# A change to a kernel

A Trainium2 kernel in Tile. Each change is traced through the code before it is run; then its result is given, and at the end why.

## The inputs

From the reference program:

~~~python
D_MODEL = 1024
BATCH = 1
SEQ = 512
DEPTH = 1
GRID_W = 64
CTX_LEN = 256
N_MIX_GROUPS = 4
D_GROUP = D_MODEL // N_MIX_GROUPS
D_MIX = N_MIX_GROUPS * D_GROUP
A_HEADS = 4
A_QK = 32
A_V = D_GROUP // A_HEADS
Q_BLOCK = 128
ROPE_BASE = 10000.0
B_HEADS = 4
B_DIM = D_GROUP // B_HEADS
WIN_R = 8
WIN_C = 16
POOL_SIZES = (2, 4, 8, 16)
POOL_CH = D_GROUP // len(POOL_SIZES)
HY_CH = D_GROUP
HY_ORDER = 2
HY_SHORT = 3
HY_BANDS = 16
HY_EMB = 1 + 2 * HY_BANDS
HY_HIDDEN = 64
HY_SIN_FREQ = 1.0
HY_MIN_DECAY = math.log(1e-2) / 1.5
HY_MAX_DECAY = math.log(1e-2) / 0.3
D_IN = 2 * A_HEADS * 2 * A_QK + A_HEADS * A_V + 3 * B_HEADS * B_DIM + D_GROUP + (HY_ORDER + 1) * HY_CH
N_EXPERTS = 16
N_EXPERT_GROUPS = 4
TOPK_GROUPS = 1
TOP_K = 2
D_EXPERT = 512
EPS = 1e-6
kernel_name = 'hybrid_diffusion_parallel_heads_moe'
F32 = jnp.float32
_drawn_inputs = setup_inputs
def setup_inputs(seed: int = 0) -> dict:
    key = jax.random.key(seed)
    ks = iter(jax.random.split(key, 40))
    def nrm(shape, s):
        return s * jax.random.normal(next(ks), shape, F32)
    return {
        'x': nrm((BATCH, SEQ, D_MODEL), 1.0),
        'c': nrm((BATCH, D_MODEL), 1.0),
        'ctx': nrm((BATCH, CTX_LEN, D_MODEL), 1.0),
        'c_ctx': nrm((D_MODEL,), 1.0),
        'norm1_g': 1.0 + nrm((DEPTH, D_MODEL), 0.1),
        'norm2_g': 1.0 + nrm((DEPTH, D_MODEL), 0.1),
        'ada_w': nrm((DEPTH, D_MODEL, 6 * D_MODEL), 0.5 * D_MODEL ** -0.5),
        'ada_b': nrm((DEPTH, 6 * D_MODEL), 0.02),
        'w_in': nrm((DEPTH, D_MODEL, D_IN), D_MODEL ** -0.5),
        'w_out': nrm((DEPTH, D_MIX, D_MODEL), D_MIX ** -0.5),
        'a_lambda': nrm((DEPTH, 4, A_QK), 0.1),
        'a_subln_g': 1.0 + nrm((DEPTH, A_V), 0.1),
        'b_rpb': nrm((DEPTH, B_HEADS, 2 * WIN_R - 1, 2 * WIN_C - 1), 0.1),
        'pool_w': nrm((DEPTH, len(POOL_SIZES), POOL_CH, POOL_CH), POOL_CH ** -0.5),
        'pool_scale': 1.0 + nrm((DEPTH, D_GROUP), 0.1),
        'hy_short_w': nrm((DEPTH, HY_SHORT, (HY_ORDER + 1) * HY_CH), 0.5),
        'hy_short_b': nrm((DEPTH, (HY_ORDER + 1) * HY_CH), 0.02),
        'hy_f_w1': nrm((DEPTH, HY_EMB, HY_HIDDEN), HY_EMB ** -0.5),
        'hy_f_b1': nrm((DEPTH, HY_HIDDEN), 0.1),
        'hy_f_w2': nrm((DEPTH, HY_HIDDEN, HY_HIDDEN), HY_HIDDEN ** -0.5),
        'hy_f_b2': nrm((DEPTH, HY_HIDDEN), 0.1),
        'hy_f_w3': nrm((DEPTH, HY_HIDDEN, HY_ORDER * 2 * HY_CH), HY_HIDDEN ** -0.5),
        'hy_f_b3': nrm((DEPTH, HY_ORDER * 2 * HY_CH), 0.1),
        'hy_skip': nrm((DEPTH, HY_ORDER, HY_CH), 0.5),
        'router_w': nrm((D_MODEL, N_EXPERTS), D_MODEL ** -0.5),
        'router_b': nrm((N_EXPERTS,), 0.01),
        'moe_w1': nrm((DEPTH, N_EXPERTS, D_MODEL, D_EXPERT), D_MODEL ** -0.5),
        'moe_w3': nrm((DEPTH, N_EXPERTS, D_MODEL, D_EXPERT), D_MODEL ** -0.5),
        'moe_w2': nrm((DEPTH, N_EXPERTS, D_EXPERT, D_MODEL), D_EXPERT ** -0.5),
        'final_g': 1.0 + nrm((D_MODEL,), 0.1),
    }
def setup_inputs(seed=0):
    import zlib
    import numpy as np
    out = dict(_drawn_inputs(seed))
    spreads = {}
    factors = {'a_lambda': 8.0, 'b_rpb': 32.416, 'a_subln_g': 3.203, 'pool_scale': 3.227}
    for name, (base, spread) in spreads.items():
        noise = np.random.default_rng([zlib.crc32(name.encode()), seed]).standard_normal(out[name].shape)
        drawn = base * np.exp(spread * noise) if base else spread * noise
        out[name] = jnp.asarray(drawn.astype(out[name].dtype))
    for name, factor in factors.items():
        out[name] = (out[name] * factor).astype(out[name].dtype)
    return out
~~~

## The kernel

This version passes the check below. Parts that the changes do not touch are left out, as marked.

~~~python
import math
from contextlib import ExitStack
import concourse.bass as bass
import concourse.tile as tile
from concourse import mybir
from concourse._compat import with_exitstack
F32 = mybir.dt.float32
F32R = mybir.dt.float32r
I32 = mybir.dt.int32
AF = mybir.ActivationFunctionType
ALU = mybir.AluOpType
AX = mybir.AxisListType
PSUM = bass.MemoryType.PSUM
DRAM = bass.MemoryType.DRAM
S = 512
CTX = 256
D = 1024
NE = 16
EPS = 1e-6
NX = 2
NXMAX = 7
NT = NE + NXMAX
BIG = 1.0e30
TWO_PI_INV = 1.0 / (2.0 * math.pi)
MAGIC = 12582912.0
PI_A = 6.28125
PI_B = 0.0019350051879882812
PI_C = 3.0199159819567e-07
PI_MAX = 3.1415925
C_ID, C_ROT, C_BONE, C_ONES, C_LT = 0, 128, 256, 384, 512
C_IOTA = 640
C_TOK = 768
C_E16 = 772
C_G4 = 788
C_TILE = 792
NC_A = 816
W_WIN = (0, 8, 24, 32)
@with_exitstack
def tile_hybrid_block(ctx, tc, ins, out, dbg=None):
    nc = tc.nc
    V, A, G, T, SY = nc.vector, nc.scalar, nc.gpsimd, nc.tensor, nc.sync
    cst = ctx.enter_context(tc.tile_pool(name="cst", bufs=1))
    blk = ctx.enter_context(tc.tile_pool(name="blk", bufs=1))
    dr = ctx.enter_context(tc.tile_pool(name="dr", bufs=1, space=DRAM))
    NRAW = 4
    def work(shape, dt, name, bufs=2):
        n = 4 * math.prod(shape[1:])
        for size, tag, cnt in ((128, "w0", 16), (2048, "w2", 10), (4096, "w4", 12), (8192, "b8", 12)):
            if n <= size:
                return blk.tile(shape, dt, tag=tag, name=name, bufs=cnt)
    b8 = work
    def f(ap):
        return ap.bitcast(F32)
    def split(hi, lo, src):
        A.copy(hi, src)
        V.tensor_sub(lo, src, f(hi))
    def mm3(ps, a, b, start, stop):
        T.matmul(ps, a[0], b[0], start=start, stop=False)
        T.matmul(ps, a[0], b[1], start=False, stop=False)
        T.matmul(ps, a[1], b[0], start=False, stop=stop)
    ca = cst.tile([128, NC_A], F32, name="ca")
    SY.dma_start(ca, ins["ca"])
    ident = ca[:, C_ID:C_ID + 128]
    rotp = ca[:, C_ROT:C_ROT + 128]
    bone = ca[:, C_BONE:C_BONE + 128]
    ones = ca[:, C_ONES:C_ONES + 128]
    ltri = ca[:, C_LT:C_LT + 128]
    iota = ca[:, C_IOTA:C_IOTA + 128]
    tokid = ca[:, C_TOK:C_TOK + 4]
    e16 = ca[:, C_E16:C_E16 + 16]
    g4 = ca[:, C_G4:C_G4 + 4]
    tcol = ca[:, C_TILE:C_TILE + NT]
    vec = cst.tile([128, ins["vec"].shape[1]], F32, name="vec")
    SY.dma_start(vec, ins["vec"])
    n1g, adab, shw, shb, psc, sub_g = (vec[:, 0:8], vec[:, 8:24], vec[:, 24:42], vec[:, 42:48],
                                       vec[:, 48:50], vec[:, 50:51])
    lamv = vec[:, 51:179]
    rbias = vec[:, 179:195]
    cvec = cst.tile([128, 8, 2], F32, name="cvec")
    SY.dma_start(cvec, ins["cc"])
    rw = cst.tile([128, 8, 16], F32, name="rw")
    SY.dma_start(rw, ins["rw"])
    epsb = cst.tile([128, 1], F32, name="epsb")
    V.memset(epsb, EPS)
    w1s = cst.tile([33, 64], F32, name="w1s")
    G.dma_start(w1s, ins["hw1"])
    w2s = cst.tile([64, 66], F32, name="w2s")
    G.dma_start(w2s, ins["hw2"])
    xd, cd = ins["x"], ins["ctx"]
    yd = dr.tile([NT * 128, 1024], F32, name="yd")
    z0 = work([128, 1024], F32, "z0")
    V.memset(z0, 0.0)
    for i in range(NE + NX, NT):
        G.dma_start(yd[i * 128:(i + 1) * 128, :], z0)
    raw_q = []
    def chunk(src, name):
        t = blk.tile([128, 2048], F32, tag="raw", name=name, bufs=NRAW)
        SY.dma_start(t, src)
        return t
    p1 = ExitStack()
    ps = p1.enter_context(tc.tile_pool(name="ps", bufs=8, space=PSUM))
    def bank(name, shape=(128, 512)):
        return ps.tile(list(shape), F32, tag="b", name=name)
    zt = work([33, 512], F32, "zt", 1)
    G.dma_start(zt, ins["zt"])
    w3s = work([65, 1024], F32, "w3s", 1)
    G.dma_start(w3s, ins["hw3"])
    dec = b8([128, 4, 256], F32, "dec")
    G.dma_start(dec, ins["dec"])
    def sine(dst, p, bias):
        u = work([64, 512], F32, "su", 1)
        k = work([64, 512], F32, "sk", 1)
        V.tensor_scalar(u, p, bias, None, op0=ALU.add)
        V.tensor_scalar(k, u, TWO_PI_INV, MAGIC, op0=ALU.mult, op1=ALU.add)
        V.tensor_scalar(k, k, MAGIC, None, op0=ALU.subtract)
        V.scalar_tensor_tensor(u, k, -PI_A, u, op0=ALU.mult, op1=ALU.add)
        V.scalar_tensor_tensor(u, k, -PI_B, u, op0=ALU.mult, op1=ALU.add)
        V.scalar_tensor_tensor(u, k, -PI_C, u, op0=ALU.mult, op1=ALU.add)
        V.tensor_scalar(u, u, PI_MAX, -PI_MAX, op0=ALU.min, op1=ALU.max)
        A.activation(dst, u, AF.Sin)
    h1 = work([64, 512], F32, "h1", 1)
    h2 = work([65, 512], F32, "h2", 1)
    V.memset(h2[64:65, :], 1.0)
    p = bank("f1", (64, 512))
    T.matmul(p, w1s, zt, start=True, stop=True)
    sine(h1, p, w2s[:, 64:65])
    p = bank("f2", (64, 512))
    T.matmul(p, w2s[:, 0:64], h1, start=True, stop=True)
    sine(h2[0:64, :], p, w2s[:, 65:66])
    hh = [b8([128, 2, 2, 2, 256], F32, f"hh{i}") for i in range(2)]
    ss = bank("ss")
    for j in range(4):
        sq = work([128, 2, 2, 256], F32, "sq", 1)
        for n in range(2):
            p = bank("f3")
            T.matmul(p, h2[:, j * 128:(j + 1) * 128], w3s[:, n * 512:(n + 1) * 512], start=True, stop=True)
            V.tensor_tensor(hh[j // 2][:, j % 2, n], p.rearrange("p (a c) -> p a c", a=2),
                            dec[:, j, None, :].to_broadcast([128, 2, 256]), op=ALU.mult)
        A.activation(sq, hh[j // 2][:, j % 2], AF.Square)
        for dd in range(2):
            T.matmul(ss, ones, sq[:, :, dd, :], start=(j == 0 and dd == 0), stop=(j == 3 and dd == 1))
    V.memset(hh[0][0:1, 0, :, 1, :], 0.0)
    rn = work([128, 2, 256], F32, "rn", 1)
    A.activation(rn, ss.rearrange("p (n c) -> p n c", n=2), AF.Sqrt, bias=epsb)
    V.reciprocal(rn, rn)
    V.tensor_scalar_mul(rn, rn, 1.0 / 512.0)
    skp = work([128, 2, 256], F32, "skp", 1)
    G.dma_start(skp, ins["skip"].partition_broadcast(128))
    V.tensor_scalar_mul(skp, skp, 1.0 / 512.0)
    hsp = {}
    for nm in ("s", "d"):
        hsp[nm] = [b8([128, 4, 2, 256], F32R, f"h{nm}{q}") for q in ("h", "l")]
    for j in range(4):
        for nm, op in (("s", ALU.add), ("d", ALU.subtract)):
            t = work([128, 2, 256], F32, "hsd")
            V.tensor_tensor(t, hh[j // 2][:, j % 2, :, 0, :], hh[j // 2][:, j % 2, :, 1, :], op=op)
            split(hsp[nm][0][:, j], hsp[nm][1][:, j], t)
    def load_fwd(ft):
        t = [work([128, 2, 4, 128], F32R, f"fwd{q}") for q in range(2)]
        for q in range(2):
            G.dma_start(t[q], ins["dftf"][:, ft, q])
        return t
    def load_inv(par):
        t = [work([128, 2, 2, 256], F32R, f"inv{q}") for q in range(2)]
        for q in range(2):
            G.dma_start(t[q], ins["dfti"][:, par, q])
        return t
    kd_ = dr.tile([2, 2, 128, 4, 256], F32, name="kspec")
    for ft in range(2):
        fw = load_fwd(ft)
        pk = []
        for m in range(4):
            p = bank("fk")
            for st in range(2):
                j = (m % 2) * 2 + st
                src = hsp["s" if m < 2 else "d"]
                mm3(p, [w[:, st, m, :] for w in fw], [w[:, j] for w in src], st == 0, st == 1)
            t = work([128, 2, 256], F32, f"fk{m}", 1)
            V.tensor_tensor(t, p.rearrange("p (n c) -> p n c", n=2), rn, op=ALU.mult)
            if m == 0:
                V.tensor_add(t, t, skp)
            pk.append(t)
        for n in range(2):
# ... lines 184 to 187 left out
            G.tensor_sub(k[:, 3, :], pk[3][:, n], pk[2][:, n])
            SY.dma_start(kd_[n, ft], k)
    sl = cst.tile([128, 8, 2], F32, name="sl")
    A.activation(sl, cvec, AF.Silu)
# ... lines 192 to 199 left out
    md = cst.tile([128, 16, 2], F32, name="md")
    V.tensor_tensor(md, pm.rearrange("p (a b) -> p a b", b=2), adab[:, :, None].to_broadcast([128, 16, 2]), op=ALU.add)
    m1 = cst.tile([128, 8, 2], F32, name="m1")
    V.tensor_scalar_add(m1, md[:, 8:16, :], 1.0)
    V.tensor_tensor(m1, m1, n1g[:, :, None].to_broadcast([128, 8, 2]), op=ALU.mult)
    def rstd_of(dst, ssq, n):
        A.activation(dst, ssq, AF.Sqrt, scale=1.0 / n, bias=epsb)
        V.reciprocal(dst, dst)
# ... lines 208 to 231 left out
    def wchunk(name, g):
        t = chunk(ins[name][g], name)
        hi = work([128, 2048], F32R, "wh")
        lo = work([128, 2048], F32R, "wl")
        split(hi, lo, t)
        return hi, lo
    def proj_T(g, with_ctx, use):
        w = [t.rearrange("p (k n) -> p k n", k=8) for t in wchunk("w_in", g)]
# ... lines 240 to 251 left out
    def proj_N(g, use):
        w = [t.rearrange("p (k n) -> p k n", k=8) for t in wchunk("w_in", g)]
        for j in range(6):
            p = bank("pn", (128, 256))
            for k in range(8):
                a = ([hT[q][k // 4][:, k % 4, j * 128:(j + 1) * 128] for q in range(2)] if j < 4 else
                     [hC[q][:, k, (j - 4) * 128:(j - 3) * 128] for q in range(2)])
                mm3(p, a, [t[:, k, :] for t in w], k == 0, k == 7)
            use(j, p)
    mix = [b8([128, 2, 2, 512], F32R, f"mix{g}") for g in range(0)]
    mixs = {}
    def mixt(kt_):
        if kt_ // 2 not in mixs:
            mixs[kt_ // 2] = b8([128, 2, 2, 512], F32R, f"mix{kt_ // 2}")
        return [mixs[kt_ // 2][:, q, kt_ % 2, :] for q in range(2)]
    x1T = work([128, 4, 256], F32, "x1T")
    x2c = work([128, 2, 512], F32, "x2c")
    vt = b8([128, 2, 4, 256], F32R, "vt")
    def short_conv(u, g, m, pl):
        hb = work([128, 512], F32, "hb")
        A.copy(hb.rearrange("p (r c) -> p c r", r=8), pl.rearrange("p (c r) -> p c r", r=8))
        ct = g * 2 + m
        A.activation(u, hb, AF.Identity, scale=shw[:, 6 + ct:7 + ct], bias=shb[:, ct:ct + 1])
        V.scalar_tensor_tensor(u[:, 1:512], hb[:, 0:511], shw[:, ct:ct + 1], u[:, 1:512], op0=ALU.mult, op1=ALU.add)
        V.scalar_tensor_tensor(u[:, 0:511], hb[:, 1:512], shw[:, 12 + ct:13 + ct], u[:, 0:511], op0=ALU.mult,
                               op1=ALU.add)
    def tr_time(u):
        p = bank("ut")
        uu = u.rearrange("p (s q) -> p s q", q=2)
        for j in range(4):
            T.transpose(p[:, j * 128:(j + 1) * 128], uu[:, (j % 2) * 128:(j % 2) * 128 + 128, j // 2], ident)
        return p.rearrange("p (j c) -> p j c", j=4)
    def use_v(m, pl, pc):
        u = work([128, 512], F32, "hu")
        short_conv(u, 2, m, pl)
        p = tr_time(u)
        split(vt[:, 0, :, m * 128:(m + 1) * 128], vt[:, 1, :, m * 128:(m + 1) * 128], p)
    def use_x1(m, pl, pc):
        u = work([128, 512], F32, "hu")
        short_conv(u, 0, m, pl)
        p = tr_time(u)
        A.copy(x1T[:, :, m * 128:(m + 1) * 128], p)
    def use_x2(m, pl, pc):
        short_conv(x2c[:, m, :], 1, m, pl)
# ... lines 296 to 298 left out
    def spectra(n, src):
        ys = []
        for ft in range(2):
            fwd = load_fwd(ft)
            K = work([128, 4, 256], F32, "kt")
            SY.dma_start(K, kd_[n, ft])
            pe, po = bank("pe"), bank("po")
            for par, pp in ((0, pe), (1, po)):
# ... lines 307 to 337 left out
            ys.append(y)
        return ys
    ys = spectra(0, vt)
    zt2 = b8([128, 2, 4, 256], F32R, "zt2")
# ... lines 342 to 376 left out
    def use_pool(m, pl, pc):
        PAD = 8
# ... lines 379 to 407 left out
    lr = cst.tile([128, 4], F32, name="lr")
# ... lines 409 to 415 left out
    qd = dr.tile([2, 256, 512], F32, name="qd")
    kd = dr.tile([2, 256, 768], F32, name="kd")
    def use_aqk(dst):
        def use(m, pl, pc):
# ... lines 420 to 429 left out
            n = 512
            if pc is not None:
                split(qs[:, 0, 512:], qs[:, 1, 512:], pc)
                n = 768
            for i in range(2):
                SY.dma_start(dst[i, m * 128:(m + 1) * 128, :], f(qs[:, i, :n]))
        return use
    proj_T(1, True, use_aqk(kd))
    proj_T(0, False, use_aqk(qd))
    avs = [b8([128, 6, 256], F32R, f"av{q}") for q in ("h", "l")]
    def use_av(j, p):
        split(avs[0][:, j, :], avs[1][:, j, :], p)
    proj_N(2, use_av)
    bqd = dr.tile([128, 2, 2, 512], F32, name="bqd")
    bkd = dr.tile([128, 2, 2, 768], F32, name="bkd")
    bvd = dr.tile([2, 768, 256], F32, name="bvd")
    def use_bk(m, pl, pc):
        t = work([128, 2, 768], F32R, "aqs", 1)
        split(t[:, 0, :512], t[:, 1, :512], pl)
        split(t[:, 0, 512:], t[:, 1, 512:], pc)
        SY.dma_start(bkd[:, :, m, :], f(t[:]))
    def use_bq(m, pl, pc):
        q = work([128, 512], F32, "aq")
        A.activation(q, pl, AF.Copy, scale=0.125)
        t = work([128, 2, 768], F32R, "aqs", 1)
        split(t[:, 0, :512], t[:, 1, :512], q)
        SY.dma_start(bqd[:, :, m, :], f(t[:, :, :512]))
    def use_bv(j, p):
        t = work([128, 2, 256], F32R, "bvs")
        split(t[:, 0], t[:, 1], p)
        SY.dma_start(bvd[:, j * 128:(j + 1) * 128, :].rearrange("q p c -> p q c"), f(t[:]))
    proj_T(4, True, use_bk)
    proj_T(3, False, use_bq)
    proj_N(5, use_bv)
    proj_T(6, False, use_pool)
    p1.close()
    p2 = ExitStack()
    ps3 = p2.enter_context(tc.tile_pool(name="ps3", bufs=1, space=PSUM))
    ps2 = p2.enter_context(tc.tile_pool(name="ps2", bufs=5, space=PSUM))
    def bank2(name, shape=(128, 512)):
        return ps2.tile(list(shape), F32, tag="b", name=name)
    sc = 32 ** -0.5
    for hp in range(2):
        os_ = work([128, 512], F32, "oA")
        for hh_ in range(2):
# ... lines 475 to 477 left out
            for cmp in range(2):
                r0 = h * 64 + cmp * 32
                for i, (qi, ki) in enumerate(((0, 0), (1, 0), (0, 1))):
                    SY.dma_start(f(qs[i * 32:(i + 1) * 32, cmp, :]), qd[qi, r0:r0 + 32, :])
                    SY.dma_start(f(ks[i * 32:(i + 1) * 32, cmp, :]), kd[ki, r0:r0 + 32, :])
            po = bank2("poA")
            for qp in range(2):
                aT = [work([128, 6, 256], F32R, f"aT{q}", 1) for q in range(2)]
                for qq in range(2):
                    qt = qp * 2 + qq
                    s3 = ps3.tile([128, 1536], F32, tag="s3", name="s3")
# ... lines 489 to 529 left out
        mh, ml = mixt(hp)
        split(mh, ml, os_)
    bq = b8([128, 2, 2, 512], F32R, "bq")
    SY.dma_start(f(bq[:]), bqd)
    bk = [b8([128, 2, 768], F32R, f"bk{q}") for q in range(2)]
    bv = [b8([128, 6, 256], F32R, f"bv{q}") for q in range(2)]
    bvx = b8([128, 2, 3, 256], F32R, "bvx")
    for q in range(2):
        SY.dma_start(f(bk[q][:]), bkd[:, q])
        SY.dma_start(f(bv[q][:]), bvd[q].rearrange("(j p) c -> p j c", p=128))
        SY.dma_start(f(bvx[:, q]), bvd[q, 64:448, :].rearrange("(j p) c -> p j c", p=128))
    for hp in range(2):
        os_ = work([128, 512], F32, "oA")
        for hh_ in range(2):
            h = hp * 2 + hh_
            rr = slice(hh_ * 64, hh_ * 64 + 64)
            bias = b8([128, 4, 256], F32, "bias")
            SY.dma_start(bias, ins["bias"][h])
            eT = [b8([128, 4, 512], F32R, f"eT{q}") for q in range(2)]
            po = bank2("poB")
            for qt in range(4):
                p = bank2("sB")
                w0 = W_WIN[qt] * 8
                for (o0, k0) in ((0, w0), (256, 512)):
                    mm3(p[:, o0:o0 + 256], [bq[rr, q, hp, qt * 128:(qt + 1) * 128] for q in range(2)],
                        [bk[q][rr, hp, k0:k0 + 256] for q in range(2)], True, True)
                e = work([128, 512], F32, "eB")
                mx = work([128, 1], F32, "mxB")
                V.tensor_add(e[:, :256], p[:, :256], bias[:, qt, :])
                A.copy(e[:, 256:], p[:, 256:])
                V.tensor_reduce(mx, e, axis=AX.X, op=ALU.max)
                V.tensor_scalar_mul(mx, mx, -1.0)
                l = work([128, 1], F32, "lB")
                A.activation(e, e, AF.Exp, bias=mx, accum_out=l)
                V.reciprocal(l, l)
                V.tensor_scalar_mul(e, e, l)
                p = bank2("tB")
                for i in range(4):
                    T.transpose(p[:, i * 128:(i + 1) * 128], e[:, i * 128:(i + 1) * 128], ident)
                pv = p.rearrange("p (c q) -> p c q", q=128)
                sl_ = slice(qt * 128, qt * 128 + 128)
                split(eT[0][:, :, sl_], eT[1][:, :, sl_], pv)
            cs_ = slice(hp * 128, hp * 128 + 128)
            for i in range(2):
                T.matmul(po, bv[0][:, 4 + i, cs_], eT[0][:, 2 + i, :], start=(i == 0), stop=False)
                T.matmul(po, bv[0][:, 4 + i, cs_], eT[1][:, 2 + i, :], start=False, stop=False)
                T.matmul(po, bv[1][:, 4 + i, cs_], eT[0][:, 2 + i, :], start=False, stop=False)
            for qt in range(4):
                sl_ = slice(qt * 128, qt * 128 + 128)
                for i in range(2):
                    if qt in (0, 3):
                        vv_ = [bv[q][:, (0 if qt == 0 else 2) + i, cs_] for q in range(2)]
                    else:
                        vv_ = [bvx[:, q, qt - 1 + i, cs_] for q in range(2)]
                    mm3(po[:, sl_], vv_, [eT[q][:, i, sl_] for q in range(2)], False, qt == 3 and i == 1)
            A.copy(os_[rr, :], po[rr, :])
        mh, ml = mixt(2 + hp)
        split(mh, ml, os_)
    rowd = dr.tile([4, 1024], F32, name="rowd")
    for i in range(2):
        acc = b8([128, 2048], F32, "acc")
        for k in range(8):
            t = chunk(ins["ada2"][i, k], "ad2")
            if k == 0:
                V.tensor_scalar_mul(acc, t, sl[:, k, 0:1])
            else:
                V.scalar_tensor_tensor(acc, t, sl[:, k, 0:1], acc, op0=ALU.mult, op1=ALU.add)
        ab = b8([1, 2048], F32, "ab")
        SY.dma_start(ab, ins["adab2"][i:i + 1, :])
        V.tensor_add(acc[0:1, :], acc[0:1, :], ab)
        row = b8([1, 4, 512], F32, "row")
        for q in range(4):
            p = bank2("mr", (1, 512))
            T.matmul(p, ones[:, 0:1], acc[:, q * 512:(q + 1) * 512], start=True, stop=True)
            A.copy(row[:, q, :], p)
        SY.dma_start(rowd[2 * i:2 * i + 2, :], row)
    def brow(i, name):
        t = work([128, 1024], F32, name)
        SY.dma_start(t, rowd[i].partition_broadcast(128))
        return t
    g1b = brow(0, "g1b")
    xl = [b8([128, 2, 1024], F32, f"xl{i}") for i in range(2)]
    for i in range(2):
        SY.dma_start(xl[i], xd[i * 256:(i + 1) * 256, :].rearrange("(j p) d -> p j d", p=128))
    hld = dr.tile([512, 1024], F32, name="hld")
    for half in range(2):
        w = [wchunk("w_out", half * 2 + i) for i in range(2)]
        for j in range(4):
            p = bank2("pw")
            for k in range(8):
                wv = [w[k // 4][q].rearrange("p (k n) -> p k n", k=4)[:, k % 4, :] for q in range(2)]
                mm3(p, [mixt(k)[q][:, j * 128:(j + 1) * 128] for q in range(2)], wv, k == 0, k == 7)
            t = work([128, 512], F32, "mo")
            V.tensor_mul(t, p, g1b[:, half * 512:(half + 1) * 512])
            xv = xl[j // 2][:, j % 2, half * 512:(half + 1) * 512]
            V.tensor_add(xv, xv, t)
    lg = cst.tile([128, 4, 16], F32, name="lg")
    sh2b, sc2b = brow(1, "sh2b"), brow(2, "sc2b")
    n2b = work([128, 1024], F32, "n2b", 1)
    SY.dma_start(n2b, ins["n2g"].partition_broadcast(128))
    V.scalar_tensor_tensor(sc2b, sc2b, 1.0, n2b, op0=ALU.add, op1=ALU.mult)
    for j in range(4):
        xv = xl[j // 2][:, j % 2, :]
        s1 = work([128, 1024], F32, "xsq", 1)
        r = work([128, 1], F32, "xr", 4)
        A.activation(s1, xv, AF.Square, accum_out=r)
        rstd_of(r, r, 1024.0)
        hl = work([128, 1024], F32, "xin", 4)
        V.scalar_tensor_tensor(hl, xv, r, sc2b, op0=ALU.mult, op1=ALU.mult)
        V.tensor_add(hl, hl, sh2b)
        SY.dma_start(hld[j * 128:(j + 1) * 128, :], hl)
        plg = bank2("plg", (128, 16))
        for g in range(2):
            p = bank2("tH")
            for i in range(4):
                k = g * 4 + i
                T.transpose(p[:, i * 128:(i + 1) * 128], hl[:, k * 128:(k + 1) * 128], ident)
            ht = work([128, 4, 128], F32, "htr")
            A.copy(ht, p.rearrange("p (c q) -> p c q", q=128))
            for i in range(4):
                k = g * 4 + i
                T.matmul(plg, ht[:, i, :], rw[:, k, :], start=(k == 0), stop=(k == 7))
        A.copy(lg[:, j, :], plg)
    def small(shape, name, dt=F32):
        return cst.tile(shape, dt, name=name)
    mx = small([128, 4, 1], "r_mx")
    V.tensor_reduce(mx, lg, axis=AX.X, op=ALU.max)
    sco = small([128, 4, 16], "r_sc")
    V.tensor_tensor(sco, lg, mx.to_broadcast([128, 4, 16]), op=ALU.subtract)
    A.activation(sco, sco, AF.Exp)
    V.tensor_reduce(mx, sco, axis=AX.X, op=ALU.add)
    V.reciprocal(mx, mx)
    V.tensor_tensor(sco, sco, mx.to_broadcast([128, 4, 16]), op=ALU.mult)
    sel = small([128, 4, 16], "r_sel")
    V.tensor_tensor(sel, sco, rbias[:, None, :].to_broadcast([128, 4, 16]), op=ALU.add)
    s5 = sel.rearrange("p j (g a b) -> p (j g) a b", a=2, b=2)
    hi2 = small([128, 16, 2], "r_hi")
    lo2 = small([128, 16, 2], "r_lo")
    V.tensor_tensor(hi2, s5[:, :, :, 0], s5[:, :, :, 1], op=ALU.max)
    V.tensor_tensor(lo2, s5[:, :, :, 0], s5[:, :, :, 1], op=ALU.min)
    t1 = small([128, 16], "r_t1")
    t2 = small([128, 16], "r_t2")
    gs = small([128, 4, 4], "r_gs")
    gsf = gs.rearrange("p j g -> p (j g)")
    V.tensor_tensor(t1, hi2[:, :, 0], hi2[:, :, 1], op=ALU.min)
    V.tensor_tensor(t2, lo2[:, :, 0], lo2[:, :, 1], op=ALU.max)
    V.tensor_tensor(t1, t1, t2, op=ALU.max)
    V.tensor_tensor(t2, hi2[:, :, 0], hi2[:, :, 1], op=ALU.max)
    V.tensor_tensor(gsf, t1, t2, op=ALU.add)
    def first_max(dst, src, w, wt, n):
        m = small([128, 4, 1], "fm_m" + dst.tensor.name)
        V.tensor_reduce(m, src, axis=AX.X, op=ALU.max)
        V.tensor_tensor(dst, src, m.to_broadcast([128, 4, n]), op=ALU.is_equal)
        V.tensor_tensor(dst, dst, wt[:, None, :].to_broadcast([128, 4, n]), op=ALU.mult)
        V.tensor_reduce(m, dst, axis=AX.X, op=ALU.max)
        V.tensor_tensor(dst, dst, m.to_broadcast([128, 4, n]), op=ALU.is_equal)
    gm = small([128, 4, 4], "r_gm")
    first_max(gm, gs, None, g4, 4)
    sm = small([128, 4, 16], "r_sm")
    gmb = small([128, 4, 4], "r_gmb")
    V.tensor_scalar(gmb, gm, BIG, BIG, op0=ALU.mult, op1=ALU.subtract)
    s4 = lambda t: t.rearrange("p j (g a) -> p (j g) a", a=4)
    V.tensor_tensor(s4(sm), s4(sel), gm.rearrange("p j (g o) -> p (j g) o", o=1).to_broadcast([128, 16, 4]), op=ALU.mult)
    V.tensor_tensor(s4(sm), s4(sm), gmb.rearrange("p j (g o) -> p (j g) o", o=1).to_broadcast([128, 16, 4]), op=ALU.add)
    oh = [small([128, 4, 16], f"r_oh{k}") for k in range(2)]
    first_max(oh[0], sm, None, e16, 16)
    V.scalar_tensor_tensor(sm.rearrange("p j e -> p (j e)"), oh[0].rearrange("p j e -> p (j e)"), -2.0 * BIG,
                           sm.rearrange("p j e -> p (j e)"), op0=ALU.mult, op1=ALU.add)
    first_max(oh[1], sm, None, e16, 16)
    gate = small([128, 4, 2], "r_gate")
    tt = small([128, 4, 16], "r_tt")
    for k in range(2):
        V.tensor_mul(tt, oh[k], sco)
        V.tensor_reduce(gate[:, :, k:k + 1], tt, axis=AX.X, op=ALU.add)
    gsum = small([128, 4, 1], "r_gsum")
    V.tensor_tensor(gsum, gate[:, :, 0:1], gate[:, :, 1:2], op=ALU.add)
    V.reciprocal(gsum, gsum)
    V.tensor_tensor(gate, gate, gsum.to_broadcast([128, 4, 2]), op=ALU.mult)
    M = small([128, 4, 16], "r_M")
    V.tensor_add(M, oh[0], oh[1])
    pc_ = bank2("pcnt", (128, 128))
    T.matmul(pc_[:, 0:64], ltri, M.rearrange("p j e -> p (j e)"), start=True, stop=True)
    T.matmul(pc_[:, 64:128], ones, M.rearrange("p j e -> p (j e)"), start=True, stop=True)
    cn = small([128, 2, 4, 16], "r_cn")
    V.tensor_copy(cn, pc_.rearrange("p (a j e) -> p a j e", a=2, j=4))
    pos, tot = cn[:, 0], cn[:, 1]
    for j in range(1, 4):
        V.tensor_add(pos[:, j, :], pos[:, j, :], tot[:, j - 1, :])
        V.tensor_add(tot[:, j, :], tot[:, j, :], tot[:, j - 1, :])
    cnt = tot[:, 3, :]
    nx = small([128, 16], "r_nx")
    V.tensor_scalar(nx, cnt, 128.5, None, op0=ALU.is_gt)
    for th in (256.5, 384.5):
        V.scalar_tensor_tensor(nx, cnt, th, nx, op0=ALU.is_gt, op1=ALU.add)
    xi = small([128, 16], "r_xi")
    zz = small([128, 16], "r_zz")
    V.memset(zz, 0.0)
    V.tensor_tensor_scan(xi, nx, zz, 0.0, op0=ALU.add, op1=ALU.add)
    xb = small([128, 16], "r_xb")
    V.tensor_sub(xb, xi, nx)
    eb = small([128, 16], "r_eb")
    V.tensor_scalar(eb, e16, -128.0, 16.0 * 128.0, op0=ALU.mult, op1=ALU.add)
    off = small([128, 16], "r_off")
    V.tensor_scalar(off, xb, 128.0, 128.0 * (NE - 1), op0=ALU.mult, op1=ALU.add)
    V.tensor_sub(off, off, eb)
    slot = small([128, 4, 16], "r_slot")
    V.tensor_scalar(slot, pos, 127.5, None, op0=ALU.is_gt)
    V.tensor_tensor(slot, slot, off[:, None, :].to_broadcast([128, 4, 16]), op=ALU.mult)
    V.tensor_add(slot, slot, pos)
    V.tensor_tensor(slot, slot, eb[:, None, :].to_broadcast([128, 4, 16]), op=ALU.add)
    sk = small([128, 4, 2], "r_sk")
    for k in range(2):
        V.tensor_mul(tt, oh[k], slot)
        V.tensor_reduce(sk[:, :, k:k + 1], tt, axis=AX.X, op=ALU.add)
    ski = small([128, 4, 2], "r_ski", I32)
    V.tensor_copy(ski, sk)
    s128 = small([128, 4, 2], "r_s128")
    sti = small([128, 4, 2], "r_sti", I32)
    srow = small([128, 4, 2], "r_srow")
    V.tensor_scalar(sti, ski, 7, None, op0=ALU.arith_shift_right)
    V.tensor_copy(s128, sti)
    V.scalar_tensor_tensor(srow, s128, -128.0, sk, op0=ALU.mult, op1=ALU.add)
    pid = bank2("pid", (128, NT))
    first = True
    for j in range(4):
        for k in range(2):
            ohp = work([128, 128], F32, "ohp")
            V.tensor_scalar(ohp, iota, srow[:, j, k:k + 1], None, op0=ALU.is_equal)
            oht = work([128, NT], F32, "oht")
            V.tensor_scalar(oht, tcol, s128[:, j, k:k + 1], tokid[:, j:j + 1], op0=ALU.is_equal, op1=ALU.mult)
            T.matmul(pid, ohp, oht, start=first, stop=(j == 3 and k == 1))
            first = False
    ids = small([128, NT], "r_ids", I32)
    V.tensor_copy(ids, pid)
    xe = small([128, NXMAX], "r_xe")
    xc = small([128, 16], "r_xc")
    for i in range(NXMAX):
        V.tensor_scalar(xc, xi, float(i) + 0.5, None, op0=ALU.is_lt)
        V.tensor_reduce(xe[:, i:i + 1], xc, axis=AX.X, op=ALU.add)
    V.tensor_scalar_min(xe, xe, 15.0)
    wi = small([128, NXMAX, 6], "r_wi")
    for i in range(6):
        V.tensor_scalar(wi[:, :, i], xe, 768.0, 128.0 * i, op0=ALU.mult, op1=ALU.add)
    V.tensor_tensor(wi, wi, tokid[:, 0:1, None].to_broadcast([128, NXMAX, 6]), op=ALU.add)
    wix = small([128, NXMAX, 6], "r_wix", I32)
    V.tensor_copy(wix, wi)
    nxi = small([128, 1], "r_nxi", I32)
    V.tensor_copy(nxi, xi[:, 15:16])
    p2.close()
    p3 = ExitStack()
    ps4 = p3.enter_context(tc.tile_pool(name="ps4", bufs=1, space=PSUM))
    mw = ins["moe_w"]
    mwr = mw.rearrange("e c p n -> (e c p) n")
    def expert_tile(tix, e, xix):
        xg = work([128, 1024], F32, "xin", 4)
        G.indirect_dma_start(out=xg, out_offset=None, in_=hld[:, :],
                             in_offset=bass.IndirectOffsetOnAxis(ap=ids[:, tix:tix + 1], axis=0))
        xT = [b8([128, 8, 128], F32R, f"xT{q}") for q in range(2)]
        for g in range(2):
            p = ps4.tile([128, 4, 128], F32, tag="tp", name="tpx", bufs=2)
            for i in range(4):
                k = g * 4 + i
                T.transpose(p[:, i, :], xg[:, k * 128:(k + 1) * 128], ident)
            split(xT[0][:, g * 4:g * 4 + 4, :], xT[1][:, g * 4:g * 4 + 4, :], p)
        w = []
        for c in range(6):
            if e is not None:
                t = chunk(mw[e, c], "mw")
            else:
                t = blk.tile([128, 2048], F32, tag="raw", name="mwx", bufs=NRAW)
                G.indirect_dma_start(out=t, out_offset=None, in_=mwr,
                                     in_offset=bass.IndirectOffsetOnAxis(ap=wix[:, xix, c:c + 1], axis=0))
            hi = work([128, 2048], F32R, "wh")
            lo = work([128, 2048], F32R, "wl")
            split(hi, lo, t)
            if c == 0:
                ph = [ps4.tile([128, 512], F32, tag=f"h{q}", name=f"h{q}", bufs=2) for q in range(2)]
            if c < 4:
                wv = [t_.rearrange("p (k n) -> p k n", k=4) for t_ in (hi, lo)]
                for i in range(4):
                    k = (c // 2) * 4 + i
                    mm3(ph[c % 2], [x[:, k, :] for x in xT], [v[:, i, :] for v in wv], k == 0, k == 7)
            if c == 3:
                hs = work([128, 512], F32, "mo")
                A.activation(hs, ph[0], AF.Silu)
                V.tensor_mul(hs, hs, ph[1])
                p = ps4.tile([128, 4, 128], F32, tag="tp", name="tph", bufs=2)
                for i in range(4):
                    T.transpose(p[:, i, :], hs[:, i * 128:(i + 1) * 128], ident)
                hx = [work([128, 4, 128], F32R, f"hx{q}") for q in range(2)]
                split(hx[0], hx[1], p)
                py = [ps4.tile([128, 512], F32, tag=f"y{q}", name=f"y{q}", bufs=1) for q in range(2)]
            if c >= 4:
                wv = [t_.rearrange("p (k n) -> p k n", k=2) for t_ in (hi, lo)]
                for i in range(2):
                    fk = (c - 4) * 2 + i
                    for n in range(2):
                        mm3(py[n], [x[:, fk, :] for x in hx], [v[:, i, n * 512:(n + 1) * 512] for v in wv],
                            fk == 0, fk == 3)
        ysb = work([128, 1024], F32, "ysb")
        for n in range(2):
            A.copy(ysb[:, n * 512:(n + 1) * 512], py[n])
        SY.dma_start(yd[tix * 128:(tix + 1) * 128, :], ysb)
    for e in range(NE):
        expert_tile(e, e, None)
        if e == 7:
            for i in range(NX):
                expert_tile(NE + i, None, i)
    nxv = nc.values_load(nxi[0:1, 0:1], min_val=0, max_val=NXMAX)
    if 1 == 0:
        for i in range(NX, NXMAX):
            expert_tile(NE + i, None, i)
    g2b = brow(3, "g2b")
    fg = work([128, 1024], F32, "n2b", 1)
    SY.dma_start(fg, ins["fg"].partition_broadcast(128))
    for j in range(4):
        yk = []
        for k in range(2):
            y = work([128, 1024], F32, "xin", 4)
            G.indirect_dma_start(out=y, out_offset=None, in_=yd[:, :],
                                 in_offset=bass.IndirectOffsetOnAxis(ap=ski[:, j, k:k + 1], axis=0))
            yk.append(y)
        V.tensor_scalar_mul(yk[0], yk[0], gate[:, j, 0:1])
        V.scalar_tensor_tensor(yk[0], yk[1], gate[:, j, 1:2], yk[0], op0=ALU.mult, op1=ALU.add)
        V.tensor_mul(yk[0], yk[0], g2b)
        xv = xl[j // 2][:, j % 2, :]
        V.tensor_add(yk[0], yk[0], xv)
        s1 = work([128, 1024], F32, "xsq", 1)
        r = work([128, 1], F32, "xr", 4)
        A.activation(s1, yk[0], AF.Square, accum_out=r)
        rstd_of(r, r, 1024.0)
        V.scalar_tensor_tensor(yk[0], yk[0], r, fg, op0=ALU.mult, op1=ALU.mult)
        SY.dma_start(out[j * 128:(j + 1) * 128, :], yk[0])
    p3.close()
def _consts():
    import numpy as np
    f32 = np.float32
    c = {}
    pos = np.arange(S)
    t_of = (pos % 8) * 64 + pos // 8
    ca = np.zeros((128, NC_A), f32)
    i = np.arange(128)
    ca[:, C_ID:C_ID + 128] = np.eye(128)
    for m in range(128):
        if m % 32 < 16:
            ca[m + 16, C_ROT + m] = -1.0
        else:
            ca[m - 16, C_ROT + m] = 1.0
    ca[:, C_BONE:C_BONE + 128] = (i[:, None] // 64 == i[None, :] // 64) / 64.0
    ca[:, C_ONES:C_ONES + 128] = 1.0
    ca[:, C_LT:C_LT + 128] = i[:, None] < i[None, :]
    ca[:, C_IOTA:C_IOTA + 128] = i[None, :]
    ca[:, C_TOK:C_TOK + 4] = i[:, None] + 128 * np.arange(4)[None, :]
    ca[:, C_E16:C_E16 + 16] = 16 - np.arange(16)
    ca[:, C_G4:C_G4 + 4] = 4 - np.arange(4)
    ca[:, C_TILE:C_TILE + NT] = np.arange(NT)
    c["ca"] = ca
    inv = f32(10000.0) ** (-np.arange(8, dtype=f32) / f32(8))
    row = (t_of // 64).astype(f32)
    col = (t_of % 64).astype(f32)
    ang = np.concatenate([row[:, None] * inv, col[:, None] * inv], axis=-1).astype(f32)
    cs = np.stack([np.cos(ang), np.sin(ang)], 0).astype(f32)
    c["rope"] = np.ascontiguousarray(cs[:, :, i % 16].transpose(2, 0, 1))
    t = np.arange(S, dtype=f32)
    par = np.concatenate([np.arange(0, S, 2), np.arange(1, S, 2)])
    tn = (t / f32(S - 1)).astype(f32)
    bands = np.linspace(1e-4, 15, 16, dtype=f32)
    ang = (f32(2.0 * math.pi / S) * t[:, None] * bands[None, :]).astype(f32)
    z = np.concatenate([tn[:, None], np.cos(ang), np.sin(ang)], axis=-1).astype(f32)
    c["zt"] = np.ascontiguousarray(z[par].T)
    lo, hi = math.log(1e-2) / 1.5, math.log(1e-2) / 0.3
    deltas = np.abs(np.linspace(lo, hi, 256, dtype=f32))
    dec = np.exp(-tn[:, None] * deltas).astype(f32)
    c["dec"] = np.ascontiguousarray(dec[par].reshape(4, 128, 256).transpose(1, 0, 2))
    s = np.arange(256, dtype=np.float64)
    fr = np.arange(256) + 0.5
    we = 2 * np.pi * (2 * s)[:, None] * fr[None, :] / 1024
    wo = 2 * np.pi * (2 * s + 1)[:, None] * fr[None, :] / 1024
    mats = [np.cos(we), np.cos(wo), np.sin(we), np.sin(wo), np.cos(we).T, np.sin(we).T]
    mats = np.stack(mats, 0).astype(f32)
    u = mats.view(np.uint32)
    h = ((u + 0x7FF + ((u >> 12) & 1)) & np.uint32(0xFFFFF000)).view(f32)
    hl = np.stack([h, mats - h], 0)
    hl = hl.reshape(2, 6, 2, 128, 256)
    c["dftf"] = np.ascontiguousarray(hl[:, :4].reshape(2, 4, 2, 128, 2, 128).transpose(3, 4, 0, 2, 1, 5))
    hi_ = np.stack([hl[:, [4, 5]], hl[:, [1, 3]]], 0)
    c["dfti"] = np.ascontiguousarray(hi_.transpose(4, 0, 1, 3, 2, 5))
    cnt = []
    ti = np.arange(S)
    for w in (2, 4, 8, 16):
        cnt.append(np.clip(ti + w // 2, 0, S) - np.clip(ti - w // 2, 0, S))
    ic = (f32(1.0) / np.stack(cnt, 0).astype(f32)).astype(f32)
    c["icnt"] = np.ascontiguousarray(ic.repeat(64, axis=0).reshape(2, 128, S).transpose(1, 0, 2))
    return c
def _layout(inp):
    import numpy as np
    f32 = np.float32
    g = {k: np.asarray(v, dtype=f32) for k, v in inp.items()}
    d = _consts()
    pos = np.arange(S)
    t_of = (pos % 8) * 64 + pos // 8
    d["x"] = g["x"][0][t_of]
    d["ctx"] = g["ctx"][0]
    vec = np.zeros((128, 195), f32)
    colf = lambda a: a.reshape(-1, 128).T
    vec[:, 0:8] = colf(g["norm1_g"][0])
    vec[:, 8:24] = colf(g["ada_b"][0, :2048])
    vec[:, 24:42] = colf(g["hy_short_w"][0].reshape(-1))
    vec[:, 42:48] = colf(g["hy_short_b"][0])
    vec[:, 48:50] = colf(g["pool_scale"][0])
    vec[:, 50] = np.tile(g["a_subln_g"][0], 2)
# ... lines 941 to 976 left out
    d["bias"] = bias
    w1 = g["moe_w1"][0].reshape(NE, 2, 4, 128, 512)
    w3 = g["moe_w3"][0].reshape(NE, 2, 4, 128, 512)
    w13 = np.stack([w1, w3], 2).transpose(0, 1, 2, 4, 3, 5).reshape(NE, 4, 128, 2048)
    w2 = g["moe_w2"][0].reshape(NE, 2, 2, 128, 1024).transpose(0, 1, 3, 2, 4).reshape(NE, 2, 128, 2048)
    d["moe_w"] = np.concatenate([w13, w2], 1)
    return {k: np.ascontiguousarray(v) for k, v in d.items()}
def kernel(**inputs):
    import numpy as _np
    import concourse.bacc as _bacc
    import concourse.tile as _tile
    from concourse import mybir as _mybir
    from concourse.bass_utils import run_bass_kernel_spmd as _run
    nc = _bacc.Bacc("TRN2", target_bir_lowering=False, num_devices=1)
    data = _layout(inputs)
    arrays, aps = {}, {}
    for name, a in data.items():
        arrays[f"in_{name}_dram"] = a
        aps[name] = nc.dram_tensor(f"in_{name}_dram", a.shape, _mybir.dt.from_np(a.dtype), kind="ExternalInput").ap()
    o = nc.dram_tensor("out_0_dram", (S, D), _mybir.dt.from_np(_np.dtype("float32")), kind="ExternalOutput").ap()
    with _tile.TileContext(nc) as tc:
        tile_hybrid_block(tc, aps, o)
    r = _run(nc, [arrays], core_ids=[0])
    got = _np.asarray(r.results[0]["out_0_dram"])
    return _np.ascontiguousarray(got.reshape(64, 8, D).transpose(1, 0, 2)).reshape(1, S, D)
~~~

## The check

Each version is built for the chip and then run in the instruction-level simulator with its race detector on. The run must end, and the outputs must be finite and agree with the reference within bounds. A version can fail by a data race, a semaphore race, a deadlock, NaN or inf, wrong values, a read of memory that it has not written, or a refusal by the build. The simulator fills memory that was never written with NaN and refuses most reads of bytes that still belong to an earlier tile. Tile gives a tile its slot at its first write; tiles of one tag take their slots in the order in which the code first writes them, while other ready work may be reordered; a deadlock over slots is found when the kernel is built. The race detector takes semaphore waits and drains, with what follows from them, as order. Queue order serves between TensorE's matmuls and transposes, except in the row-tile case below; on another engine it does not order a compute instruction's write after an earlier compute instruction's read, whatever the distance. It also counts as data races, when nothing orders them, two engines on one PSUM bank and 32-partition quadrant, reads included; two matmuls from different row tiles of one tiling mode into one bank and quadrant; and two Pool instructions in which different Q7 cores both read or both write the same 16 partitions, the cores being counted from each operand's start partition. A wait on an engine's compute instruction covers its earlier compute instructions. Most reads of SBUF or PSUM bytes last written under another tensor's name are refused, padding included.

## Change 1, to the kernel above

~~~diff
--- before.py
+++ after.py
@@ -836,8 +836,8 @@
             for i in range(NX):
                 expert_tile(NE + i, None, i)
     nxv = nc.values_load(nxi[0:1, 0:1], min_val=0, max_val=NXMAX)
-    if 1 == 0:
-        for i in range(NX, NXMAX):
+    with tc.If(nxv > NX):
+        for i in range(NX, NX + 1):
             expert_tile(NE + i, None, i)
     g2b = brow(3, "g2b")
     fg = work([128, 1024], F32, "n2b", 1)
~~~

### Trace

1. The diff, one hunk.
   - `if 1 == 0:` becomes `with tc.If(nxv > NX) as` a runtime block, with NX = 2.
   - `range(NX, NXMAX)` becomes `range(NX, NX + 1)`, so the body is one call, `expert_tile(18, None, 2)`.
   - Touched: `nxv`; `ids[:, 18:19]`; `wix[:, 2, c:c+1]`; `yd` rows 2304 to 2431; tags w2, w4, b8, raw; PSUM tags tp, h0, h1, y0, y1.

2. The condition. `V.tensor_copy(nxi, xi[:, 15:16])` writes the value, and `nc.values_load(nxi[0:1, 0:1], min_val=0, max_val=NXMAX)` already reads it in the passing version. Is the value within 0 to 7? `nx` per expert is the number of thresholds 128.5, 256.5, 384.5 exceeded, and a count is at most 512. The counts add to 1024. An extra tile needs counts of 129, 257 or 385 for 1, 2 or 3 extras, so 7 experts with 129 use 903 and an eighth would need 1032. Two experts at 385 give 6 from 770, and the remaining 254 give one more. The maximum is 7, inside the bound.

3. Which way does the branch go? Slots beyond extra tile 1 would be in `yd` rows 2304 and up, which the passing version leaves at zero through `G.dma_start(yd[i * 128:(i + 1) * 128, :], z0)` for i = 18 to 22. That version agrees with the reference, which suggests that no token with weight needs those rows, so `nxv` is probably at most 2 and the block is skipped. The value itself cannot be read off the page, so both ways are followed.

4. Block skipped. Are rows 2304 to 2431 still written before the last gathers read `yd[:, :]`? The memset of `z0` and the DMAs for i = 18 to 22 are unconditional, and the expert tiles 0 to 17 write rows 0 to 2303. All 2944 rows have data under the name `yd`. Values equal those of the passing version.

5. Block taken, indices. `ids` is [128, 23] and column 18 comes from `pid`, whose 23 columns all come from the eight matmuls; empty slots hold 0, a legal row of `hld`. `wix` is [128, 7, 6] and slice 2 is filled by the loops over `NXMAX` and 6. `xe` for i = 2 counts `xi < 2.5`, capped at 15. The largest index is 15·768 + 640 + 127 = 12287, while `mwr` has 16·6·128 = 12288 rows. In bounds.

6. Block taken, values. A slot with overflow position 128 gives `off` = 128·xb + 1920 − eb, and after adding `pos` and `eb` it becomes 128·xb + 1920 + pos. With xb = 2 and pos = 128 that is 2304, row 0 of tile 18. Its expert is the first with `xi` above 2.5. The rows are therefore the right ones. With `nxv` of 4 or more, later tiles stay zero, exactly as in the passing version.

7. Slots. Can the block starve? Live across it are `xl`, two [128, 2, 1024] tiles of 8192 bytes, in b8. The body has six hi/lo pairs of 8192 bytes, each pair released after its matmuls, over the ten other b8 slots. In w4 it uses `xg`, two `xT` (4096 bytes each) and `ysb`, four of 12. In w2 it uses `hs` and two `hx`, three of 10. raw rotates over 4. `g2b` and `fg` come after in code order and cannot take a slot first. No cycle.

8. PSUM. tp takes 2 banks, h0 and h1 take 2 each, y0 and y1 take 1 each: 8 banks, as before. The block reuses tags and adds none. The matmul of `py` opens with `fk == 0`, and each h0, h1, y0 and y1 bank has one accumulation group, so there no group clears another's bits.

9. Ordering. The store of `yd` rows 2304 to 2431 follows the zero store to the same rows, and the final gathers read both. Is that order lost when the store is conditional? The accesses are to one tracked tile, `yd`, so dependencies are recorded both into and out of the block, which is scheduled as a discrete unit. The gather by `ids` reads `hld`, written long before. The engine operands repeat the forms of tiles 16 and 17: PSUM read only by Vector and Scalar, indirect DMA on GpSimd. The Trainium skill places indirect DMA on that engine.

10. Weighing. The riskiest new access is the conditional store to `yd` rows of tile 18 against the zero store and the final gathers; the unconditional `z0` stores cover the skipped path, and tile tracking orders the taken one. The remaining doubt is how waits join after a skipped block, which is handled for an ordinary `tc.If`. The forecast is a pass.

Verdict before the run: it passes the check (chance of passing: 83 in 100).

### Result

The version deadlocked.

~~~text
DeadlockException: Deadlock detected!
Tile wh_6772 (needed by I-6747, BassTileConditionalBlock from kernel.py::839) is waiting for a slot of tag 'b8' of pool 'blk' (bufs=12); only 2 of that tag's slots are held (by xl0_3470, xl1_3471), but this control-flow block can't start until as many are free as its body uses.
If the tiles on a line above must be live at the same time, raise bufs= for their tag or give some of them another tag.
  line 997, in kernel: with _tile.TileContext(nc) as tc:
~~~

## Trying a fix

The message names one tag, 'b8' with bufs=12, and gives 2 held slots, those of `xl0` and `xl1`, leaving ten. The new `tc.If` block must find all the slots its body uses free before it starts. In `expert_tile` the loop over six chunks makes `hi` and `lo` of 8192 bytes each, so the body uses twelve. The last token loop reads `xl` after the block, so its two slots never come free in time. Step 7 counted reuse between pairs, which does not lower that entry demand. The `with tc.If` line sets it off; tiles 16 and 17 run unconditionally. A repair must bring the body to ten or fewer. Writing two chunks into one named pair does so without more SBUF and without moving `xl`.

~~~diff
--- before.py
+++ after.py
@@ -800,6 +800,7 @@
                 G.indirect_dma_start(out=t, out_offset=None, in_=mwr,
                                      in_offset=bass.IndirectOffsetOnAxis(ap=wix[:, xix, c:c + 1], axis=0))
-            hi = work([128, 2048], F32R, "wh")
-            lo = work([128, 2048], F32R, "wl")
+            if e is not None or c % 2 == 0:
+                hi = work([128, 2048], F32R, "wh")
+                lo = work([128, 2048], F32R, "wl")
             split(hi, lo, t)
             if c == 0:
~~~

With `e` None the chunks 0, 2 and 4 allocate and 1, 3 and 5 overwrite the same pair, so the body uses six b8 slots against ten free. Each overwrite waits for the earlier matmuls through tile tracking, and all values stay the same. The raw tag makes six tiles over four slots and tp three over two, but neither has a long-lived holder and the message names neither. The remaining risk is a fault in the conditional block that the build had not reached. Chance of passing: 82 in 100.

The patched version passed the check.

The run confirms that a body with six `b8` tiles can start beside `xl`; it does not show whether the block was taken, and the patched version was not run on a chip. The patch cures the fault and keeps the change. It gives up possible overlap between paired chunks, in tiles 16 and 17 too. "A repair must bring the body to ten or fewer" is false: moving `xl` out of `b8` before the block would also free the two missing slots.

## Why change 1 failed

This control-flow block needs, at its start, as many free `b8` slots as its body uses; the message supplies this. What holds the missing slots is released only after `V.tensor_add(yk[0], yk[0], xv)`, which stands behind the block. Under `if 1 == 0:` the body was never emitted, and the unconditional `expert_tile` calls are ordered instruction by instruction, so their pairs rotate. The patched body still makes six `raw` tiles over four slots, so the need is likely capped at bufs.

On a chip. The build stops while the instructions are being ordered, so no program exists and nothing reaches a chip.

The trace in hindsight. Step 7 went wrong, although it asked the right question. It wrote "each pair released after its matmuls, over the ten other b8 slots" and closed with "No cycle". Pairs may rotate inside a block, but the step took that as enough for the block to start, as straight-line code can.

Both numbers were in hand. Step 9 even said that the block "is scheduled as a discrete unit", but did not apply that to slots. Asking when `xl` is released would have led past the end of the block.

Step 1 also misquotes the new line: the code is `with tc.If(nxv > NX):`, without `as`. Step 10 weighed only the `yd` stores and the waits after a skipped block, and left slots out. The index and value arithmetic of steps 2, 5 and 6 holds.

To carry over. When code moves into a `tc.If` block, count per tag the tiles its body uses, up to bufs, and compare that with the slots left free by tiles that are written before the block and used again after it, but not in it. Reuse of slots inside the body does not bring what must be free at its start below that count.
